# A change to a kernel

A Trainium2 kernel in Tile. Each change is traced through the code before it is run; then its result is given, and at the end why.

## The inputs

From the reference program:

~~~python
D_MODEL = 1024
BATCH = 1
SEQ = 512
DEPTH = 1
N_ATTN_HEADS = 8
HEAD_DIM = 64
ATTN_WIDTH = N_ATTN_HEADS * HEAD_DIM
POOL_WIDTH = D_MODEL - ATTN_WIDTH
POOL_WINDOWS = (2, 4, 8, 16)
N_POOL_GROUPS = len(POOL_WINDOWS)
POOL_GROUP = POOL_WIDTH // N_POOL_GROUPS
IN_WIDTH = 3 * ATTN_WIDTH + POOL_WIDTH
MOBA_BLOCK = 256
MOBA_TOPK = 3
QUERY_CHUNK = 32
D_FF = 4 * D_MODEL
EPS = 1e-6
N_MEM = 256
R_HEAD = 64
R_HEADS = D_MODEL // R_HEAD
R_WIDTH = R_HEADS * R_HEAD
R_LORA_W = 64
R_LORA_A = 64
R_LORA_G = 160
LNX_EPS = 64e-5
N_HEADS = 16
N_KV = 4
N_HG = N_HEADS // N_KV
CMP_BLOCK = 32
CMP_STRIDE = 16
CMP_HIDDEN = 256
SEL_BLOCK = 64
SEL_TOPK = 16
WINDOW = 512
Q_BLOCK = 32
FORCE_SCORE = 1e4
REL_BUCKETS = 32
REL_MAX_DIST = 128
CA_HEADS = 4
CA_HEAD_DIM = D_MODEL // CA_HEADS
D_FF_2 = 2816
CONV_W = 3
NORM_EPS = 1e-6
QK_EPS = 1e-6
RWKV_COLS = 3 * R_WIDTH + R_LORA_W + R_LORA_A + R_LORA_G
NSA_KV = N_KV * HEAD_DIM
GATE_COLS = 2 * D_MODEL
_drawn_inputs = setup_inputs
def setup_inputs(seed=0):
    out = dict(first_inputs(seed))
    for name, value in second_inputs(seed + 1).items():
        if name != "x":
            out[name + "_2"] = value
    return out
def setup_inputs(seed=0):
    import zlib
    import numpy as np
    out = dict(_drawn_inputs(seed))
    spreads = {}
    factors = {'norm_mix': 3.377,
     'pool_scale': 4.211,
     'norm_mlp': 2.721,
     'rel_bias_2': 195.312,
     'norm_mix_2': 4.297,
     'rwkv_w2_2': 4.836,
     'rwkv_a0_2': 4.141,
     'rwkv_kk_2': 44.296,
     'rwkv_ka_2': 5.61,
     'rwkv_lnx_w_2': 64.0,
     'rwkv_lnx_b_2': 64.0,
     'nsa_q_gain_2': 26.073,
     'nsa_k_gain_2': 26.021,
     'cmp_pe_k_2': 8.0,
     'cmp_pe_v_2': 26.664,
     'norm_cross_2': 8.0,
     'norm_mem_2': 8.0,
     'ca_q_gain_2': 8.0,
     'ca_k_gain_2': 8.0,
     'norm_ffn_2': 28.702,
     'ffn_conv_b_2': 38.498}
    for name, (base, spread) in spreads.items():
        noise = np.random.default_rng([zlib.crc32(name.encode()), seed]).standard_normal(out[name].shape)
        drawn = base * np.exp(spread * noise) if base else spread * noise
        out[name] = __import__('jax').numpy.asarray(drawn.astype(out[name].dtype))
    for name, factor in factors.items():
        out[name] = (out[name] * factor).astype(out[name].dtype)
    return out
~~~

## The kernel

This version passes the check below. Parts that the changes do not touch are left out, as marked.

~~~python
from contextlib import ExitStack, contextmanager
import numpy as np
import concourse.bass as bass
import concourse.tile as tile
from concourse import mybir
F32 = mybir.dt.float32
F32R = mybir.dt.float32r
I32 = mybir.dt.int32
AF = mybir.ActivationFunctionType
OP = mybir.AluOpType
AX = mybir.AxisListType
PSUM = bass.MemoryType.PSUM
T = 512
D = 1024
EPS = 1e-6
BIG = 1e30
EM = float(np.exp(-0.5))
def vec_layout():
    cols, n = {}, 0
    for name, k in [("norm_mix", 8), ("norm_mlp", 8), ("norm_final", 8), ("pool_scale", 4),
                    ("norm_mix_2", 8), ("mu", 27), ("w0", 8), ("a0", 8), ("kk", 8), ("ka", 8),
                    ("rk", 8), ("lnx_w", 8), ("lnx_b", 8), ("q_gain", 1), ("k_gain", 3),
                    ("norm_cross", 8), ("norm_mem", 8), ("ca_q_gain", 2), ("ca_k_gain", 2),
                    ("norm_ffn", 8), ("conv", 66), ("conv_b", 22)]:
        cols[name] = n
        n += k
    return cols, n
VC, NV = vec_layout()
class Gen:
    def __init__(self, tc, A, out, ctx):
        self.tc, self.nc, self.A, self.out, self.ctx = tc, tc.nc, A, out, ctx
        self.n = 0
        self.sx = ""
        self.turn, self.bd, self.pools, self.right = {}, {}, [], []
    def pool(self, name, bufs, **k):
        return self.ctx.enter_context(self.tc.tile_pool(name=name, bufs=bufs, **k))
    def f(self, tag="f", dt=F32, shape=(128, T)):
        self.n += 1
        for t in (tag + self.sx, tag, "f" + self.sx, "f"):
            for pool, bufs in self.pools[::-1]:
                if t in bufs:
                    return pool.tile(list(shape), dt, name=f"{tag}_{self.n}", tag=t, bufs=bufs[t])
    def weave(self, *streams):
        live = [[0.0, i, n, g, c] for i, (n, g, c) in enumerate(streams)]
        while live:
            for s in sorted(live, key=lambda s: s[:2]):
                self.sx = s[2]
                try:
                    w = next(s[3])
                except StopIteration:
                    live.remove(s)
                    break
                if w is not None:
                    s[0] += w / s[4]
                    break
        self.sx = ""
    def run(self, gen):
        for _ in gen:
            pass
    def open_r(self, **bufs):
        c = self.tc.tile_pool(name=f"r{self.n}", bufs=1, side="right", reuse_waits="tile")
        p = c.__enter__()
        self.pools.insert(0, (p, bufs))
        self.right.append(c)
        return p
    def close_r(self):
        self.right.pop().__exit__(None, None, None)
        del self.pools[0]
    def open_x(self, **bufs):
        self.xp = self.open_r(**bufs)
        return [self.xtile(k, F32) for k in range(8)]
    def xtile(self, k, dt):
        self.n += 1
        return self.xp.tile([128, T], dt, name=f"x{k}_{self.n}", tag=f"x{k}", bufs=1)
    def reserve(self, **widths):
        for t, w in widths.items():
            self.f(t, shape=(128, w))
    def const(self, name, shape, dt=F32):
        return self.pools[-1][0].tile(list(shape), dt, name=name, tag=name, bufs=1)
    def ps(self, tag):
        self.n += 1
        tag = tag + self.sx if tag + self.sx in self.banks else tag
        tags = self.banks[tag]
        self.turn[tag] = self.turn.get(tag, -1) + 1
        t = tags[self.turn[tag] % len(tags)]
        return self.pp.tile([128, 512], F32, name=f"ps{tag}_{self.n}", tag=t, bufs=1)
    def vec(self, name, i=0):
        c = VC[name] + i
        return self.vt[:, c:c + 1]
    @contextmanager
    def phase(self, name, **bufs):
        with self.tc.tile_pool(name=name, bufs=1, reuse_waits="tile") as p:
            self.pools.append((p, bufs))
            yield
            self.pools.pop()
    def setup(self):
        nc, A = self.nc, self.A
# ... lines 98 to 102 left out
        self.vt = self.cp.tile([128, NV], F32, name="vt")
        self.zer = self.cp.tile([1, 128], F32R, name="zer")
        self.nc.vector.memset(self.zer.bitcast(F32), 0.0)
        self.ident = self.cp.tile([128, 128], F32, name="ident")
        self.ones = self.cp.tile([128, 128], F32, name="ones")
        self.blk = self.cp.tile([128, 2, 64], F32, name="blk")
# ... lines 109 to 111 left out
    def rsqrt(self, dst, x, n):
        v = self.nc.vector
        m = x.shape[0]
        h = self.f("sm", shape=(128, 32))[:m, :n]
        t = self.f("sm", shape=(128, 32))[:m, :n]
        v.tensor_scalar(dst.bitcast(I32), x.bitcast(I32), 1, None, op0=OP.logical_shift_right)
        v.tensor_scalar(dst.bitcast(I32), dst.bitcast(I32), -1.0, float(0x5F3759DF), op0=OP.mult, op1=OP.add)
        v.tensor_scalar(h, x, -0.5, None, op0=OP.mult)
        for _ in range(3):
            v.tensor_tensor(t, dst, dst, OP.mult)
            v.tensor_tensor(t, t, h, OP.mult)
            v.scalar_tensor_tensor(dst, t, 1.5, dst, OP.add, OP.mult)
    def split(self, src, tag="act", scale=None):
        nc = self.nc
        h, l = self.f(tag, F32R), self.f(tag, F32R)
        if scale is None:
            nc.scalar.copy(h, src)
            nc.vector.tensor_tensor(l, src, h.bitcast(F32), OP.subtract)
        else:
            nc.scalar.activation(h, src, AF.Copy, scale=scale)
            nc.vector.scalar_tensor_tensor(l, src, scale, h.bitcast(F32), OP.mult, OP.subtract)
        return h, l
# ... lines 134 to 158 left out
    def bcast(self, col, n=T, tag="f"):
        nc = self.nc
        p = self.ps("n")
        for i in range(n // 128):
            nc.tensor.transpose(p[:, i * 128:(i + 1) * 128], col[:, i:i + 1].to_broadcast([128, 128]), self.ident)
        r = self.f(tag)
        nc.scalar.copy(r[:, :n], p[:, :n])
        return r
    def wload(self, src, n):
        ws = self.f("ws", shape=(128, 1024))
        self.nc.sync.dma_start(ws[:, :n], src)
        return ws
    def wsplit(self, src, n, ws=None):
        nc = self.nc
        if ws is None:
            ws = self.wload(src, n)
        wh, wl = self.f("wh", F32R, (128, 1024)), self.f("wl", F32R, (128, 1024))
        nc.scalar.copy(wh[:, :n], ws[:, :n])
        nc.vector.tensor_tensor(wl[:, :n], ws[:, :n], wh[:, :n].bitcast(F32), OP.subtract)
        return wh, wl
    def gemm(self, *a, **k):
        self.run(self.gemm_g(*a, **k))
    def gemm_g(self, W, tiles, acts, evac, k0=0, n=T):
        nc = self.nc
        K = len(acts)
# ... lines 184 to 197 left out
    def gemm_tok(self, *a, **k):
        self.run(self.gemm_tok_g(*a, **k))
    def gemm_tok_g(self, W, acts, evac, toks=4, ws=None):
        nc = self.nc
        K = len(acts)
        ps = []
# ... lines 204 to 221 left out
    def q_stack(self, q, par, scale):
        nc = self.nc
        st = self.f("qst", F32R)
        a = slice(64 * par, 64 * par + 64)
        b = slice(64 - 64 * par, 128 - 64 * par)
        nc.scalar.activation(st[a], q[a], AF.Copy, scale=scale)
        nc.vector.scalar_tensor_tensor(st[b], q[a], scale, st[a].bitcast(F32), OP.mult, OP.subtract)
        return st
    def k_stack(self, k, par):
        t = self.f("ld")
        for b in range(2):
            self.nc.sync.dma_start(t[64 * b:64 * b + 64], k[64 * par:64 * par + 64])
        return self.split(t, tag="kst")
    def attend(self, qst, kst, bias, V, o, first, last, gate=None):
# ... lines 236 to 239 left out
        P = []
# ... lines 241 to 271 left out
    def o_evac(self, O, o, par):
        nc = self.nc
        a = slice(64 * par, 64 * par + 64)
        b = slice(64 - 64 * par, 128 - 64 * par)
        t = self.f("ot")
        nc.scalar.copy(t[a], o[b])
        nc.vector.tensor_tensor(O[a], o[a], t[a], OP.add)
    def v_evac(self, VT, p, heads, rcol):
        nc = self.nc
        src = p[:, :heads * 64].rearrange("p (h d) -> p h d", d=64)
        dst = VT.rearrange("p (h s d) -> p h s d", s=2, d=64)
        nc.scalar.activation(dst[:, :, 0], src, AF.Copy, scale=rcol)
        nc.vector.scalar_tensor_tensor(dst[:, :, 1], src, rcol, dst[:, :, 0].bitcast(F32), OP.mult, OP.subtract)
    def xsplit(self, x, gain):
        xs = []
        for k in range(8):
            h, l, g = self.f("xh", F32R), self.f("xl", F32R), self.vec(gain, k)
            self.nc.scalar.activation(h, x[k], AF.Copy, scale=g)
            self.nc.vector.scalar_tensor_tensor(l, x[k], g, h.bitcast(F32), OP.mult, OP.subtract)
            xs.append((h, l))
        return xs
    def block1(self):
        nc, A = self.nc, self.A
# ... lines 295 to 310 left out
        def evac_res(t, p):
            nc.vector.tensor_tensor(x[t], p, x[t], OP.add)
# ... lines 313 to 316 left out
        def evac_last(t, p):
            evac_res(t, p)
            s = acc[0] if t == 0 else self.f("sq")
            nc.scalar.activation(s, x[t], AF.Square)
            if t == 0:
                nc.vector.tensor_scalar(acc[1], s, gf2[:, 0:1], None, op0=OP.mult)
            else:
                nc.vector.scalar_tensor_tensor(acc[1], s, gf2[:, t:t + 1], acc[1], OP.mult, OP.add)
                nc.vector.tensor_tensor(acc[0], acc[0], s, OP.add)
# ... lines 326 to 332 left out
                def evac_up(t, p):
                    a = self.f("f")
                    nc.scalar.activation(a, p, AF.Relu)
                    nc.vector.tensor_tensor(a, a, rs2, OP.mult)
                    nc.scalar.activation(a, a, AF.Square)
                    hid.append(self.split(a, tag="act" if t % 16 < 8 else "hid"))
# ... lines 339 to 343 left out
            def others():
                yield from self.cross_v()
                yield from self.cross_k([3])
# ... lines 347 to 349 left out
    def mixer1(self, x, xs, cat, inv, wp, ws):
        nc, A = self.nc, self.A
        VT, col = {}, []
        def evac_v(i):
            def ev(t, p):
                if not col:
                    col.append(self.norm_stats(x))
                VT[i, t] = self.f("VT", F32R)
                self.v_evac(VT[i, t], p, 4, col[0][:, t:t + 1])
            return ev
# ... lines 360 to 368 left out
        def evac(t, p):
            q = self.f("qk")
            nc.vector.tensor_tensor(q, p, rs, OP.mult)
            qk[t] = q
        def pairs():
            for pr in range(4):
                while 4 + pr not in qk:
                    yield None
                O = self.f("o")
# ... lines 378 to 409 left out
        def rest():
            yield from self.gemm_g(A["w_qku"], [2, 6, 3, 7], xs, evac)
            yield from self.gemm_g(A["w_qku"], range(8, 12), xs, evac_u)
        self.weave(("", pairs(), 48.0), ("", rest(), 30.0))
    def block2(self, x, acc, xs):
        nc, V = self.nc, self.nc.vector
# ... lines 416 to 426 left out
        self.colf = self.cp.tile([128, 4], F32, name="colf")
# ... lines 428 to 445 left out
    def shifted(self, p, mu):
        nc = self.nc
        y = self.f("rkv")
        nc.scalar.activation(y, p, AF.Copy, scale=self.mu1[:, mu:mu + 1])
        nc.vector.scalar_tensor_tensor(y[:, 1:], p[:, :T - 1], self.vec("mu", mu), y[:, 1:], OP.mult, OP.add)
        return y
    def rwkv_consts(self):
        nc, A = self.nc, self.A
# ... lines 454 to 467 left out
        nc.vector.memset(self.lead[:, 0:520:65], 1.0)
    def head_stats(self, sq, scale, eps, floor=None):
        nc = self.nc
        p = self.ps("n")
# ... lines 472 to 487 left out
        nc, V, S = self.nc, self.nc.vector, self.nc.scalar
# ... lines 489 to 511 left out
    def rwkv_fronts(self, xs):
        for pr in range(8):
            yield from self.rwkv_front(pr, xs, pr % 2, pr // 2)
            if pr % 2:
                self.rwkv_solve(pr // 2)
                yield 1.0
    def rwkv_state(self):
        nc, A = self.nc, self.A
        self.rp = self.pools[-1][0]
        zero = lambda n, w: self.const(n, [128, w])
        self.yr = [zero(f"yr{i}", 1024).rearrange("p (h c t) -> p h c t", h=2, c=8) for i in range(2)]
        self.ne, self.et = (zero(n, 512).rearrange("p (c t) -> p c t", c=4) for n in ("ne", "et"))
        for t in (self.yr[0][:64], self.yr[1][:64], self.ne, self.et):
            nc.gpsimd.memset(t, 0.0)
        self.cen = self.const("cen", [128, 64])
        nc.sync.dma_start(self.cen, A["cen"])
        self.decay = self.const("decay", [128, 8, 2, 8])
    def rwkv_backs(self):
        for h in range(2):
            self.nc.sync.dma_start(self.decay[64:, :, h], self.decd[:, 64 * h:64 * h + 64].rearrange("r k c -> k r c"))
        ops = yield from self.rwkv_operands(0)
        last = iter(())
        for pr in range(8):
            out = {}
            def operands():
                if pr < 7:
                    out["ops"] = yield from self.rwkv_operands(pr + 1)
            live = [self.rwkv_chain(pr, out, *ops), operands(), last]
            while live:
                for g in list(live):
                    try:
                        yield next(g)
                    except StopIteration:
                        live.remove(g)
            last = self.rwkv_finish(pr, *out["y"])
            ops = out.get("ops")
        yield from last
    def rwkv_front(self, pr, xs, j, b):
        nc, A, V, S = self.nc, self.A, self.nc.vector, self.nc.scalar
        z = {}
        def evac(t, p):
            i = (t - 3) // 8
            z[i] = self.shifted(p, i * 8 + pr)
# ... lines 555 to 557 left out
        wh, wl = self.wsplit(A["w_lora"][pr], 512)
        S.copy(wh[64:96, 384:512], wl[64:96, 384:512].bitcast(F32))
        st = self.st
        def lora(n, s):
            p = self.ps("a")
            nc.tensor.matmul(p, wh[:, s:s + 128], st[n], start=True, stop=False)
            nc.tensor.matmul(p, wl[:, s:s + 128], st[n], start=False, stop=True)
            return p
# ... lines 566 to 591 left out
        sq = self.f("f")
        S.activation(sq, k, AF.Square, scale=self.vec("kk", pr))
# ... lines 594 to 597 left out
        S.activation(f, tha, AF.Identity, bias=self.half[:, 24 + pr:25 + pr], scale=self.half[:, 16 + pr:17 + pr])
        V.tensor_tensor(k, k, f, OP.mult)
        V.scalar_tensor_tensor(tha, tha, 1.0, kn, OP.add, OP.mult)
        AR = self.f("ar", shape=(128, 1024)).rearrange("p (e c t) -> p e c t", e=2, t=64)
# ... lines 602 to 604 left out
        KB = self.f("kb", shape=(128, 1024)).rearrange("p (c e t) -> p c e t", c=8, e=2)
# ... lines 606 to 609 left out
        TA, TR = (self.f("lt", shape=(128, 1024)).rearrange("p (h c t) -> p h c t", h=2, c=8) for _ in range(2))
        for h in range(2):
            hs = slice(64 * h, 64 * h + 64)
            for q in range(2):
                p = self.ps("a").rearrange("p (c e t) -> p c e t", c=4, e=2)
                for c in range(4):
                    nc.tensor.matmul(p[:, c], KB[hs, 4 * q + c].rearrange("p e t -> p (e t)"), AR[hs, :, 4 * q + c],
                                     start=True, stop=True)
                for e, X in enumerate((TA, TR)):
                    V.tensor_tensor(X[:, h, 4 * q:4 * q + 4], p[:, :, e],
# ... lines 620 to 626 left out
        p = self.ps("a")
        nc.tensor.matmul(p, self.blk.rearrange("p a b -> p (a b)"), r, start=True, stop=True)
        V.tensor_tensor(v, v, p, OP.mult)
        nc.sync.dma_start(self.vgd[pr, 2], v)
        yield 3.0
    def rwkv_solve(self, b):
        nc, V = self.nc, self.nc.vector
# ... lines 634 to 639 left out
        Y = self.f("ys").rearrange("p (c s) -> p c s", s=32)
        pr = self.f("yp")
        nc.sync.dma_start(Y, self.A["y0"])
        for t in range(1, 32):
# ... lines 644 to 651 left out
    def rwkv_operands(self, pr):
        nc, V, S = self.nc, self.nc.vector, self.nc.scalar
        j, b = pr % 2, pr // 2
        dma = nc.sync.dma_start
        tags = iter(("bk",) * 3 if j else ("ws", "wh", "wl"))
        big = lambda t: self.f(t, shape=(128, 1024)).rearrange("p (h c t) -> p h c t", h=2, c=8)
        fl = lambda a: a.rearrange("p h c t -> p (h c t)")
        KB = self.f("kb", shape=(128, 1024)).rearrange("p (c n) -> p c n", c=8)
        dma(KB.rearrange("p c n -> p (c n)"), self.kbd[pr])
        v = self.f("v")
        dma(v, self.vgd[pr, 0])
        L1, L3, L4 = big(next(tags)), big(next(tags)), big(next(tags))
        VS, VU, YR = big("vs"), big("vu"), self.yr[j]
        Y0, Y1, X0 = (self.f("yc", shape=(128, 128)).rearrange("p (c s) -> p c s", s=32) for _ in range(3))
        src = self.ydr[b].rearrange("(j k n) r s -> j k r n s", j=2, k=2)[j]
        for k in range(2):
            r = slice(32 * k, 32 * k + 32)
            dma(YR[r].rearrange("p h c t -> p (h c) t")[:, :, r], src[k])
        ta = self.tad[pr].rearrange("p (h c t) -> p h c t", h=2, c=8)
        for g in range(4):
# ... lines 672 to 676 left out
        for h in range(2):
            a = slice(64 * h, 64 * h + 64)
            dma(YR[64:, h], self.vgd[pr, 7][a].rearrange("p (c t) -> p c t", c=8))
            dma(L1[64:, h], self.vgd[pr, 6][a].rearrange("p (c t) -> p c t", c=8))
        dma(fl(L1)[:64], self.tad[pr][:64])
        dma(fl(L4), self.trd[pr])
        V.transpose(X0, Y0)
        yield 1.0
        for h in range(2):
            p = self.ps("a")
            for c in range(8):
                a = slice(64 * h, 64 * h + 64)
                nc.tensor.transpose(p[:, 64 * c:64 * c + 64], KB[a, c], self.ident[a, a])
            S.copy(L3[:, h].rearrange("p c t -> p (c t)"), p)
            yield 0.9
        for h in range(2):
            p = self.ps("a")
            for c in range(8):
                a = slice(64 * h, 64 * h + 64)
                nc.tensor.matmul(p[:64, 64 * c:64 * c + 64], v[a, 64 * c:64 * c + 64], self.cen[a], start=True, stop=True)
            S.copy(VS[:64, h].rearrange("p c t -> p (c t)"), p[:64])
            yield 0.9
        dma(fl(VU)[:64], fl(VS)[:64])
        p = self.ps("a").rearrange("p (c t) -> p c t", c=4)
        for c in range(4):
            nc.tensor.matmul(p[:, c, :32], self.ne[:, c], X0[:, c], start=True, stop=True)
        for g in range(4):
            r = slice(32 * g, 32 * g + 32)
            S.copy(self.et[r, :, r], p[r, :, :32])
        p = self.ps("a").rearrange("p (c t) -> p c t", c=4)
        for c in range(4):
            nc.tensor.matmul(p[:, c, :32], self.et[:, c], Y1[:, c], start=True, stop=True)
        for g in range(4):
            r = slice(32 * g, 32 * g + 32)
            S.copy(YR[:32, g // 2, g % 2::2, 32:], p[r, :, :32])
        yield 2.0
        return L1, L3, L4, VS, VU, YR
    def rwkv_chain(self, pr, out, L1, L3, L4, VS, VU, YR):
        nc, V, S = self.nc, self.nc.vector, self.nc.scalar
        Y = self.f("y", shape=(128, 1024)).rearrange("p (c n) -> p c n", c=8)
        for c in range(8):
            p = self.ps("b").rearrange("p (e h t) -> p e h t", e=4, h=2)[:64]
            n = 128 if c else 64
            for h in range(2):
                nc.tensor.matmul(p[:, 0, h], L1[:n, h, c], VS[:n, h, c], start=True, stop=True)
            rhs = self.f("rh", shape=(128, 128)).rearrange("p (h t) -> p h t", h=2)[:64]
            S.copy(rhs, p[:, 0])
            for h in range(2):
                nc.tensor.matmul(p[:, 1, h], YR[:64, h, c], rhs[:, h], start=True, stop=True)
            V.tensor_copy(VU[64:, :, c], p[:, 1])
            if c < 7:
                for h in range(2):
                    nc.tensor.matmul(p[:, 2, h], L3[:, h, c], VU[:, h, c], start=True, stop=True)
                d = self.decay[64:, pr, :, c:c + 1].to_broadcast([64, 2, 64])
                S2 = VS[64:, :, c + 1]
                if c == 0:
                    V.tensor_tensor(S2, p[:, 2], d, OP.mult)
                else:
                    V.tensor_tensor(S2, p[:, 2], VS[64:, :, c], OP.add)
                    V.tensor_tensor(S2, S2, d, OP.mult)
            if c % 4 == 0:
                yp = self.ps("o").rearrange("p (c h v) -> p c h v", c=4, h=2)[:64]
            for h in range(2):
                y = yp[:, c % 4, h]
                nc.tensor.matmul(y, L4[:, h, c], VU[:, h, c], start=True, stop=c == 0)
                if c:
                    nc.tensor.matmul(y, YR[64:, h, c], VS[64:, h, c], start=False, stop=True)
            if c % 4 == 3:
                S.copy(Y[:64, c - 3:c + 1].rearrange("p c n -> p (c n)"), yp.rearrange("p c h v -> p (c h v)"))
            yield 1.2
        g, bv = self.f("vgb"), self.f("vgb")
        nc.sync.dma_start(g, self.vgd[pr, 1])
        nc.sync.dma_start(bv, self.vgd[pr, 2])
        out["y"] = Y[:64], g, bv
    def rwkv_finish(self, pr, Y, g, bv):
        nc, V, S = self.nc, self.nc.vector, self.nc.scalar
        sq = self.f("y", shape=(128, 1024))[:64]
        S.activation(sq, Y.rearrange("p c n -> p (c n)"), AF.Square)
        st = self.f("sm", shape=(128, 32))[:64]
        ms, col = st[:, 0:16], st[:, 16:32]
        V.tensor_reduce(ms, sq.rearrange("p (g v) -> p g v", v=64), AX.X, OP.add)
        V.tensor_scalar(ms, ms, 1.0 / 64, 64e-5, op0=OP.mult, op1=OP.add)
        self.rsqrt(col, ms, 16)
        Yv = Y.rearrange("p c (h v) -> p (c h) v", h=2)
        V.tensor_tensor(Yv, Yv, col[:, :, None].to_broadcast([64, 16, 64]), OP.mult)
        yield 1.0
        p = self.ps("a")
        for c in range(8):
            nc.tensor.transpose(p[:, 64 * c:64 * c + 64], Y[:, c], self.ident[:64, :64])
        y = self.f("yo")
        S.activation(y, p, AF.Identity, bias=self.vec("lnx_b", pr), scale=self.vec("lnx_w", pr))
        V.tensor_tensor(y, y, bv, OP.add)
        V.tensor_tensor(y, y, g, OP.mult)
        nc.sync.dma_start(self.yrd[pr], y)
        if "y_r" in self.dbg:
            nc.sync.dma_start(self.dbg["y_r"][pr * 128:(pr + 1) * 128], y)
        yield 2.2
    def projections(self, xs):
        nc, A, S = self.nc, self.A, self.nc.scalar
        W = A["w_in2"]
        def plain(t, p):
            z = self.f("f")
            S.copy(z, p)
            nc.gpsimd.dma_start(self.kvd[t - 35], z)
        yield from self.gemm_g(W, range(35, 39), xs, plain)
        yield from self.nsa_compressed()
        def normed(t, p):
            gain = self.vec("q_gain") if t < 35 else self.vec("k_gain", 1 if t < 41 else 2)
            z = self.head_norm(p, gain)
            nc.gpsimd.dma_start(self.qd[t - 27] if t < 35 else self.kvd[t - 35], z)
        yield from self.gemm_g(W, range(39, 43), xs, normed)
        for gp in range(2):
            def evac_v(t, p):
                z = self.f("f")[:, :256]
                S.copy(z, p)
                nc.gpsimd.dma_start(self.vd[gp, t], z)
            yield from self.gemm_tok_g(A["w_vsw"][gp], xs, evac_v)
        yield from self.gemm_g(W, range(27, 35), xs, normed)
    def merge_gates(self, xs, tiles):
        def evac(t, p):
            z = self.f("f")
            self.nc.scalar.activation(z, p, AF.Tanh, scale=0.5)
            self.nc.gpsimd.dma_start(self.zmd[t - 43], z)
        yield from self.gemm_g(self.A["w_in2"], tiles, xs, evac)
    def nsa_consts(self):
        nc, A = self.nc, self.A
        tab = self.const("tab", [32, 16])
        nc.sync.dma_start(tab, A["rel"])
        for n, w, dst in (("f", 1056, self.gfd), ("r", 640, self.grd)):
            for c in range(0, w, 512):
# ... lines 807 to 810 left out
                p = self.ps("b")[:16, :m]
                nc.tensor.matmul(p, tab, oh, start=True, stop=True)
                nc.vector.scalar_tensor_tensor(mk, p, -1.0, mk, OP.mult, OP.add)
                if n == "f":
                    nc.sync.dma_start(dst[:, c:c + m], mk)
                else:
                    nc.sync.dma_start(dst[:, :, c:c + m], mk[:, None].to_broadcast([16, 128, m]))
        gt = self.f("f")
# ... lines 819 to 826 left out
        nc, A, V, S = self.nc, self.A, self.nc.vector, self.nc.scalar
# ... lines 828 to 861 left out
    def head_norm(self, p, gain):
        nc = self.nc
        z = self.f("f")
        nc.scalar.activation(z, p, AF.Square)
        rn = self.head_stats(z, 1.0 / 64, EPS)
        nc.scalar.copy(z, rn)
        nc.vector.scalar_tensor_tensor(z, p, gain, z, OP.mult, OP.mult)
        return z
    def nsa(self):
        nc, A, V, S = self.nc, self.A, self.nc.vector, self.nc.scalar
        for gp in range(2):
            yield from self.nsa_groups(gp, *self.cmp)
    def nsa_compressed(self):
        nc, A, V, S = self.nc, self.A, self.nc.vector, self.nc.scalar
        k = lambda n, w: self.rp.tile([128, w], F32R, name=n, tag=n, bufs=1)
        self.cmp = kc2, vc = (k("kch", 128), k("kcl", 128)), k("vc", 512).rearrange("p (g s d) -> p g s d", g=4, s=2)
        self.gt = self.rp.tile([128, 4, 48], F32, name="gt", tag="gt", bufs=1)
# ... lines 879 to 882 left out
        def load(i):
            t = self.f("src")
            nc.sync.dma_start(t, self.kvd[i])
            return t
# ... lines 887 to 891 left out
        kc, sq = self.f("f")[:, :128], self.f("f")[:, :128]
# ... lines 893 to 914 left out
        yield 1.0
    def norm_col(self, sq):
        nc = self.nc
        n = sq.shape[0]
        p = self.ps("n")
        nc.tensor.matmul(p[:, 0:1], sq, self.ones[:n, :1], start=True, stop=True)
        ms, col = self.f("sm", shape=(128, 32))[:, :1], self.f("col", shape=(128, 8))
        nc.vector.tensor_scalar(ms, p[:, 0:1], 1.0 / n, EPS, op0=OP.mult, op1=OP.add)
        self.rsqrt(col[:, :1], ms, 1)
        return col
    def nsa_groups(self, gp, kc, vc):
        nc, A, V, S = self.nc, self.A, self.nc.vector, self.nc.scalar
        kst = {}
        for br in (1, 2):
            for par in range(2):
                kst[br, par] = self.k_stack(self.kvd[2 + 2 * br + gp], par)
        VT = self.f("vt", F32R, (128, 4 * 4 * 128)).rearrange("p (t k n) -> p t k n", t=4, k=4)
        for t2 in range(2):
            z = self.f("ld").rearrange("p (t k d) -> p t k d", t=2, d=64)
            for t in range(2):
                nc.sync.dma_start(z[:, t].rearrange("p k d -> p (k d)"), self.vd[gp, 2 * t2 + t])
# ... lines 936 to 938 left out
        for gl in range(2):
            g = 2 * gp + gl
            qst = {}
            for i in range(2):
                q = self.f("ld")
                nc.sync.dma_start(q, self.qd[2 * g + i])
                for par in range(2):
                    qst[2 * i + par] = self.q_stack(q, par, -0.125)
            cb = self.f("ld")
            nc.sync.dma_start(cb, bass.AP(tensor=self.gfd.tensor, offset=self.gfd.offset + 4 * g * 1056 + 513,
                                          ap=[[1056, 4], [-16, 32], [1, 512]]))
# ... lines 950 to 954 left out
            for h in range(4):
                for i in range(2):
                    nc.tensor.matmul(ps, kz[:, i, 96 - 32 * h:224 - 32 * h], qst[h], start=h + i == 0, stop=h + i == 4)
            V.tensor_tensor(cb, ps, cb, OP.add)
            ps = self.ps("b")
# ... lines 960 to 978 left out
            for i in range(4):
                nc.tensor.transpose(ps[:, i * 128:i * 128 + 128], e[:, i * 128:i * 128 + 128], self.ident)
            pc = self.split(ps, tag="pc")
            yield 6.0
            O = None
            for h in range(4):
                hd = 4 * g + h
                par = h % 2
                if par == 0:
                    O = self.f("o")
                bias = self.f("bias")
                nc.sync.dma_start(bias, bass.AP(tensor=self.grd.tensor, offset=self.grd.offset + hd * 128 * 640 + 127,
                                                ap=[[639, 128], [1, 512]]))
                o = self.ps("o")
                hs = slice(32 * h, 32 * h + 32)
                for i in range(2):
                    nc.tensor.matmul(o, vc[hs, g].rearrange("p s d -> p (s d)"), pc[i][hs], start=i == 0, stop=False)
                for br in (1, 2):
                    kv = 2 * (br - 1) + gl
                    self.attend(qst[h], kst[br, gl], bias, lambda j: VT[:, j, kv], o,
                                False, br == 2, gate=self.gt[:, :, 3 * hd + br])
                    yield 3.6
                self.o_evac(O, o, par)
                if par == 1:
                    pr = hd // 2
                    nc.sync.dma_start(self.ynd[pr], O)
                    if "y_n" in self.dbg:
                        nc.sync.dma_start(self.dbg["y_n"][pr * 128:(pr + 1) * 128], O)
    def branch(self, W, src, gates, dst, tags=("act",) * 8, f="f", gb="gb"):
        nc, V = self.nc, self.nc.vector
        y = []
        for k in range(8):
            t = self.f(f)
            nc.sync.dma_start(t, src[k])
            if tags[k] == "act":
                y.append(self.split(t))
            else:
                hl = self.f(tags[k], F32R, (128, 1024))
                h, l = hl[:, :512], hl[:, 512:]
                nc.scalar.copy(h, t)
                V.tensor_tensor(l, t, h.bitcast(F32), OP.subtract)
                y.append((h, l))
        def evac(n, p):
            g = self.f(gb)
            nc.sync.dma_start(g, self.zmd[gates + n])
            V.scalar_tensor_tensor(g, g, 1.0, p, OP.add, OP.mult)
            dst(n, g)
        yield from self.gemm_g(W, range(8), y, evac)
    def mix(self):
        nc, A, V = self.nc, self.A, self.nc.vector
        mg = []
        def merge(n, g):
            t = self.f("gb")
            nc.sync.dma_start(t, self.brd[n])
            V.tensor_tensor(g, g, t, OP.add)
            mg.append(self.split(g, tag="act", scale=0.5))
        self.run(self.branch(A["w_br_n"], self.ynd, 8, merge))
        x = self.open_x()
        for k in range(8):
            nc.sync.dma_start(x[k], self.x2d[k])
        rs = self.bcast(self.colf)
        for k in range(8):
            V.scalar_tensor_tensor(x[k], x[k], self.vec("norm_final", k), rs, OP.mult, OP.mult)
            if "first" in self.dbg:
                nc.sync.dma_start(self.dbg["first"][k * 128:(k + 1) * 128], x[k])
        def evac_res(t, p):
            V.tensor_tensor(x[t], p, x[t], OP.add)
            if "h1" in self.dbg:
                nc.sync.dma_start(self.dbg["h1"][t * 128:(t + 1) * 128], x[t])
# ... lines 1048 to 1050 left out
        nc, A, V, S = self.nc, self.A, self.nc.vector, self.nc.scalar
# ... lines 1052 to 1068 left out
    def cross_k(self, heads):
        nc, A, V, S = self.nc, self.A, self.nc.vector, self.nc.scalar
        for h in heads:
            ms, col, rs = self.mem
            z = []
            def evac(t, p):
                a = self.f("cz")[:, :256]
                V.tensor_tensor(a, p[:, :256], rs[:, :256], OP.mult)
                z.append(a)
            yield from self.gemm_g(A["w_cak"], [2 * h, 2 * h + 1], ms, evac, n=256)
            rn = self.bcast(self.norm_stats(z, n=256, d=256), n=256, tag="cz")
            for i in range(2):
# ... lines 1081 to 1083 left out
    def cross_v(self):
        nc, A, V, S = self.nc, self.A, self.nc.vector, self.nc.scalar
        ms, col, rs = self.mem
        for h in range(4):
            def evac_v(t, p):
                a = self.f("cz")[:, :256]
                S.activation(a, p, AF.Copy, scale=col[:, t:t + 1])
                nc.sync.dma_start(self.cvd[t, h // 2, :, 256 * (h % 2):256 * (h % 2) + 256], a)
            yield from self.gemm_tok_g(A["w_cav"][h], ms, evac_v, toks=2)
    def cross(self):
        nc, A, V, S = self.nc, self.A, self.nc.vector, self.nc.scalar
        x = self.x
        K, VX = [], {}
# ... lines 1097 to 1102 left out
        for i in range(2):
            for j in range(2):
                t = self.f("f")
                nc.sync.dma_start(t, self.cvd[j, i])
                VX[i, j] = self.split(t)
        xs = [self.split(x[k], scale=self.vec("norm_cross", k)) for k in range(8)]
        rs = self.bcast(self.norm_stats(x))
        acts = []
        for h in range(4):
            z = []
            def evac(t, p):
                a = self.f("f")
                V.tensor_tensor(a, p, rs, OP.mult)
                z.append(a)
# ... lines 1117 to 1119 left out
            for i in range(2):
                V.scalar_tensor_tensor(z[i], z[i], self.vec("ca_q_gain", i), rn, OP.mult, OP.mult)
                q.append(self.split(z[i], scale=-1.0 / 16))
            st = self.f("sm", shape=(128, 32))
            m, s, r = st[:, 0:4], st[:, 4:8], st[:, 8:12]
            P = []
            for i in range(4):
# ... lines 1127 to 1133 left out
                pt = self.f("f")[:, :256]
                S.activation(pt, ps, AF.Exp, bias=m[:, i:i + 1], scale=-1.0, accum_out=s[:, i:i + 1])
                V.reciprocal(r[:, i:i + 1], s[:, i:i + 1])
                V.tensor_scalar(pt, pt, r[:, i:i + 1], None, op0=OP.mult)
                P.append(pt)
            pt = []
            for j in range(2):
                ps = self.ps("b")
                for i in range(4):
                    nc.tensor.transpose(ps[:, i * 128:i * 128 + 128], P[i][:, j * 128:j * 128 + 128], self.ident)
                pt.append(self.split(ps))
            for d in range(2):
                o = self.ps("o")
                c = 256 * (h % 2) + 128 * d
                ops = [(VX[h // 2, j][a][:, c:c + 128], pt[j][b]) for j in range(2) for a, b in ((0, 0), (0, 1), (1, 0))]
                for n, (a, b) in enumerate(ops):
                    nc.tensor.matmul(o, a, b, start=n == 0, stop=n == 5)
                acts.append(self.split(o))
        def evac_res(t, p):
            V.tensor_tensor(x[t], p, x[t], OP.add)
            if "h2" in self.dbg:
                nc.sync.dma_start(self.dbg["h2"][t * 128:(t + 1) * 128], x[t])
        self.gemm(A["w_cao"], range(8), acts, evac_res)
    def ffn(self):
        nc, A, V, S = self.nc, self.A, self.nc.vector, self.nc.scalar
        x = self.x
        xs = [self.split(x[k], scale=self.vec("norm_ffn", k)) for k in range(8)]
        rs = self.bcast(self.norm_stats(x))
        hid = []
        for n in range(22):
            def evac_a(t, p):
                a, y, u = self.f("f"), self.f("f"), self.f("f")
                V.tensor_tensor(a, p, rs, OP.mult)
                S.activation(y, a, AF.Identity, bias=self.vec("conv_b", n), scale=self.vec("conv", 44 + n))
                V.scalar_tensor_tensor(y[:, 1:], a[:, :T - 1], self.vec("conv", 22 + n), y[:, 1:], OP.mult, OP.add)
                V.scalar_tensor_tensor(y[:, 2:], a[:, :T - 2], self.vec("conv", n), y[:, 2:], OP.mult, OP.add)
                S.activation(u, y, AF.Tanh, scale=0.5)
                V.scalar_tensor_tensor(u, u, 1.0, y, OP.add, OP.mult)
                V.tensor_tensor(u, u, rs, OP.mult)
                hid.append(u)
            self.gemm(A["w_fup"], [n], xs, evac_a)
            def evac_b(t, p):
                V.tensor_tensor(hid[n], hid[n], p, OP.mult)
                hid[n] = self.split(hid[n], scale=0.5)
            self.gemm(A["w_fup"], [22 + n], xs, evac_b)
        def evac_out(t, p):
            y = self.f("f")
            V.tensor_tensor(y, p, x[t], OP.add)
            nc.sync.dma_start(self.out[t * 128:(t + 1) * 128], y)
        self.gemm(A["w_fdn"], range(8), hid, evac_out)
def emit(tc, A, out, dbg={}):
    nc = tc.nc
    with ExitStack() as ctx:
        g = Gen(tc, A, out, ctx)
        g.dbg = dbg
        scr = lambda n, s: setattr(g, n, nc.dram_tensor(n, s, F32, kind="Internal").ap())
        for n, s in dict(x2d=(8, 128, T), yrd=(8, 128, T), ynd=(8, 128, T), gtd=(128, T), gfd=(16, 1056),
                         grd=(16, 128, 640), adr=(4, 2, 4, 8, 32, 32), ydr=(4, 64, 32, 32), decd=(8, 128, 8), kbd=(8, 128, 1024), trd=(8, 128, 1024), tad=(8, 128, 1024), vgd=(8, 8, 128, T),
                         kvd=(8, 128, T), qd=(8, 128, T), vd=(2, 4, 128, 256), zmd=(16, 128, T), brd=(8, 128, T),
                         ckd=(8, 128, 256), cvd=(2, 2, 128, T)).items():
            scr(n, s)
        g.setup()
        with g.phase("b1", act=16, f=3, sq=4, rs=3):
            xs = g.block1()
        g.banks = {"g": "01", "g_p": "23", "a": "45", "n": "6", "n_p": "7", "b": "67"}
        g.close_r()
        with g.phase("rec"):
            g.rwkv_state()
            with g.phase("pa1", f=7, src_p=2, blk=2, cw=2, lt=3, kb=1, rkv=6, ar=1, cum=2, cx=1, ys=1, yp=1, f_p=4, cx_p=1, ws_p=2, wh_p=2, wl_p=2, **{"as": 1}):
                g.rwkv_consts()
                g.reserve(rkv=512, f=512, cum=520, cx=512, ar=1024, kb=1024, lt=1024, ys=512, yp=512, src_p=512, blk=1024,
                          cw=1024, cx_p=512, f_p=512, ws_p=1024, wh_p=1024, wl_p=1024, **{"as": 1024})
                g.run(g.rwkv_low(xs))
                def others():
                    yield from g.projections(xs)
                    yield from g.merge_gates(xs, range(43, 59))
                g.weave(("", g.rwkv_fronts(xs), 240.0), ("_p", others(), 200.0))
            g.close_r()
            g.banks = {"a": "01", "b": "23", "n": "2", "o": "4", "a_b": "5", "b_b": "6", "o_b": "7", "g_b": "56"}
            with g.phase("pa2", f=4, ld=3, qst=6, kst=8, p=8, pt=4, bias=2, pc=2, kz=2, o=2, ot=1, vt=1,
                         kb=2, v=2, bk=3, vs=2, vu=2, yc=6, vgb=4, y=3, yo=1, rh=2):
                g.reserve(kb=1024, v=512, vs=1024, vu=1024, yc=128, rh=128, ld=512, kst=512, vt=2048, qst=512, f=512, pc=512, bias=512)
                def put(n, y):
                    nc.sync.dma_start(g.brd[n], y)
                def right():
                    yield from g.rwkv_backs()
                    yield from g.branch(A["w_br_r"], g.yrd, 0, put, "kb kb vs vu bk bk bk y".split(), "vgb", "vgb")
                g.weave(("", g.nsa(), 190.0), ("_b", right(), 240.0))
        g.banks = {"g": "01", "n": "2", "a": "34", "b": "56", "o": "7"}
        with g.phase("tail", act=60, f=16, gb=3):
            g.mix()
            g.cross()
            g.ffn()
        g.close_r()
def packw(W):
    K, N = W.shape
    return np.ascontiguousarray(W.reshape(K // 128, 128, N // 128, 128).transpose(2, 1, 0, 3)).reshape(N // 128, 128, K)
def tokw(W):
    K, N = W.shape
    return np.ascontiguousarray(W.reshape(K // 128, 128, N).transpose(1, 0, 2)).reshape(128, K // 128 * N)
def bucket_table(dist):
    first = list(range(17)) + [19, 21, 24, 27, 31, 35, 40, 46, 52, 59, 67, 77, 87, 99, 113]
    b = np.searchsorted(first, np.maximum(dist, 0), side="right") - 1
    oh = (b[None, :] == np.arange(32)[:, None]) & (dist >= 0)[None]
    return oh.astype(np.float32), np.tile(np.where(dist < 0, BIG, 0.0).astype(np.float32), (16, 1))
def constants():
    c = {}
    p = np.arange(128)[:, None]
    col = np.arange(512)[None, :]
    dist = p + 384 - col
    c["alibi"] = np.where(dist >= 0, dist, BIG * 512).astype(np.float32)
# ... lines 1245 to 1252 left out
    c["cen"] = (np.tile(np.eye(64), (2, 1)) - 1.0 / 64).astype(np.float32)
# ... lines 1254 to 1261 left out
def layout(inp):
# ... lines 1263 to 1272 left out
    vec = np.zeros((128, NV), np.float32)
    def put(name, arr):
        arr = np.asarray(arr).reshape(-1, 128)
        vec[:, VC[name]:VC[name] + arr.shape[0]] = arr.T
    put("norm_mix", g["norm_mix"][0])
    put("norm_mlp", g["norm_mlp"][0])
    put("norm_final", g["norm_final"])
    put("norm_mix_2", g["norm_mix_2"][0])
    mu = g["rwkv_mu_2"][0]
    put("mu", np.concatenate([mu, np.zeros(96, np.float32)]))
    for n, m in [("w0", "w0"), ("a0", "a0"), ("kk", "kk"), ("ka", "ka"), ("rk", "rk"), ("lnx_w", "lnx_w"), ("lnx_b", "lnx_b")]:
        put(n, g[f"rwkv_{m}_2"][0])
    w = g["w_in_2"][0]
    n0 = 3360
# ... lines 1287 to 1304 left out
    put("q_gain", np.tile(g["nsa_q_gain_2"][0], 2))
    put("k_gain", np.tile(g["nsa_k_gain_2"][0][:, None], (1, 2, 1)))
# ... lines 1307 to 1311 left out
    a["c2"] = np.ascontiguousarray(np.concatenate([k2, k2, v2], 1).reshape(2, 128, 192))
    a["w_br_r"] = packw(g["w_branch_rwkv_2"][0])
    a["w_br_n"] = packw(g["w_branch_nsa_2"][0])
    a["w_mix"] = packw(g["w_mix_out_2"][0])
# ... lines 1316 to 1323 left out
    for n in ("norm_cross", "norm_mem", "norm_ffn", "ca_q_gain", "ca_k_gain"):
        put(n, g[n + "_2"][0])
    put("conv", g["ffn_conv_2"][0])
    put("conv_b", g["ffn_conv_b_2"][0])
    put("pool_scale", g["pool_scale"][0])
    a["vec"] = vec
    return a
def kernel(**inputs):
    import concourse.bacc as bacc
    from concourse.bass_utils import run_bass_kernel_spmd
    arrays = layout(inputs)
    nc = bacc.Bacc("TRN2", target_bir_lowering=False, num_devices=1)
    A = {k: nc.dram_tensor("in_" + k, v.shape, F32, kind="ExternalInput").ap() for k, v in arrays.items()}
    out = nc.dram_tensor("out_0", (D, T), F32, kind="ExternalOutput").ap()
    with tile.TileContext(nc) as tc:
        emit(tc, A, out)
    r = run_bass_kernel_spmd(nc, [{"in_" + k: v for k, v in arrays.items()}], core_ids=[0])
    return np.ascontiguousarray(r.results[0]["out_0"].T)[None]
~~~

## The check

Each version is built for the chip and then run in the instruction-level simulator with its race detector on. The run must end, and the outputs must be finite and agree with the reference within bounds. A version can fail by a data race, a semaphore race, a deadlock, NaN or inf, wrong values, a read of memory that it has not written, or a refusal by the build. The simulator fills memory that was never written with NaN and refuses most reads of bytes that still belong to an earlier tile. Tile gives a tile its slot at its first write; tiles of one tag take their slots in the order in which the code first writes them, while other ready work may be reordered; a deadlock over slots is found when the kernel is built.

## Change 1, to the kernel above

~~~diff
--- before.py
+++ after.py
@@ -713,44 +713,48 @@
         return L1, L3, L4, VS, VU, YR
     def rwkv_chain(self, pr, out, L1, L3, L4, VS, VU, YR):
         nc, V, S = self.nc, self.nc.vector, self.nc.scalar
-        Y = self.f("y", shape=(128, 1024)).rearrange("p (c n) -> p c n", c=8)
-        for c in range(8):
+        Yt = self.f("y", shape=(128, 1280))
+        Y = Yt[:64].rearrange("p (c n) -> p c n", c=10)
+        for c in range(9):
             p = self.ps("b").rearrange("p (e h t) -> p e h t", e=4, h=2)[:64]
+            if c:
+                for h in range(2):
+                    nc.tensor.matmul(p[:, 0, h], L4[:, h, c - 1], VU[:, h, c - 1], start=True, stop=c == 1)
+                    if c > 1:
+                        nc.tensor.matmul(p[:, 0, h], YR[64:, h, c - 1], VS[64:, h, c - 1], start=False, stop=True)
+            if c == 8:
+                S.copy(Y[:, 7], p[:, 0].rearrange("p h t -> p (h t)"))
+                break
             n = 128 if c else 64
             for h in range(2):
-                nc.tensor.matmul(p[:, 0, h], L1[:n, h, c], VS[:n, h, c], start=True, stop=True)
-            rhs = self.f("rh", shape=(128, 128)).rearrange("p (h t) -> p h t", h=2)[:64]
-            S.copy(rhs, p[:, 0])
+                nc.tensor.matmul(p[:, 1, h], L1[:n, h, c], VS[:n, h, c], start=True, stop=True)
+            r = 8 + c % 2
+            if c:
+                S.copy(Y[:, c - 1:r + 1:r + 1 - c], p[:, 0:2].rearrange("p e h t -> p e (h t)"))
+            else:
+                S.copy(Y[:, r], p[:, 1].rearrange("p h t -> p (h t)"))
+            rhs = Y[:, r].rearrange("p (h t) -> p h t", h=2)
             for h in range(2):
-                nc.tensor.matmul(p[:, 1, h], YR[:64, h, c], rhs[:, h], start=True, stop=True)
-            V.tensor_copy(VU[64:, :, c], p[:, 1])
+                nc.tensor.matmul(p[:, 2, h], YR[:64, h, c], rhs[:, h], start=True, stop=True)
+            V.tensor_copy(VU[64:, :, c], p[:, 2])
             if c < 7:
                 for h in range(2):
-                    nc.tensor.matmul(p[:, 2, h], L3[:, h, c], VU[:, h, c], start=True, stop=True)
+                    nc.tensor.matmul(p[:, 3, h], L3[:, h, c], VU[:, h, c], start=True, stop=True)
                 d = self.decay[64:, pr, :, c:c + 1].to_broadcast([64, 2, 64])
                 S2 = VS[64:, :, c + 1]
                 if c == 0:
-                    V.tensor_tensor(S2, p[:, 2], d, OP.mult)
+                    V.tensor_tensor(S2, p[:, 3], d, OP.mult)
                 else:
-                    V.tensor_tensor(S2, p[:, 2], VS[64:, :, c], OP.add)
+                    V.tensor_tensor(S2, p[:, 3], VS[64:, :, c], OP.add)
                     V.tensor_tensor(S2, S2, d, OP.mult)
-            if c % 4 == 0:
-                yp = self.ps("o").rearrange("p (c h v) -> p c h v", c=4, h=2)[:64]
-            for h in range(2):
-                y = yp[:, c % 4, h]
-                nc.tensor.matmul(y, L4[:, h, c], VU[:, h, c], start=True, stop=c == 0)
-                if c:
-                    nc.tensor.matmul(y, YR[64:, h, c], VS[64:, h, c], start=False, stop=True)
-            if c % 4 == 3:
-                S.copy(Y[:64, c - 3:c + 1].rearrange("p c n -> p (c n)"), yp.rearrange("p c h v -> p (c h v)"))
             yield 1.2
         g, bv = self.f("vgb"), self.f("vgb")
         nc.sync.dma_start(g, self.vgd[pr, 1])
         nc.sync.dma_start(bv, self.vgd[pr, 2])
-        out["y"] = Y[:64], g, bv
-    def rwkv_finish(self, pr, Y, g, bv):
+        out["y"] = Yt, g, bv
+    def rwkv_finish(self, pr, Yt, g, bv):
         nc, V, S = self.nc, self.nc.vector, self.nc.scalar
-        sq = self.f("y", shape=(128, 1024))[:64]
+        Y, sq = Yt[:64, :1024].rearrange("p (c n) -> p c n", c=8), Yt[64:, :1024]
         S.activation(sq, Y.rearrange("p c n -> p (c n)"), AF.Square)
         st = self.f("sm", shape=(128, 32))[:64]
         ms, col = st[:, 0:16], st[:, 16:32]
@@ -1211,13 +1215,13 @@
             g.close_r()
             g.banks = {"a": "01", "b": "23", "n": "2", "o": "4", "a_b": "5", "b_b": "6", "o_b": "7", "g_b": "56"}
             with g.phase("pa2", f=4, ld=3, qst=6, kst=8, p=8, pt=4, bias=2, pc=2, kz=2, o=2, ot=1, vt=1,
-                         kb=2, v=2, bk=3, vs=2, vu=2, yc=6, vgb=4, y=3, yo=1, rh=2):
-                g.reserve(kb=1024, v=512, vs=1024, vu=1024, yc=128, rh=128, ld=512, kst=512, vt=2048, qst=512, f=512, pc=512, bias=512)
+                         kb=2, v=2, bk=3, vs=2, vu=2, yc=6, vgb=4, y=2, yo=1):
+                g.reserve(kb=1024, v=512, vs=1024, vu=1024, yc=128, ld=512, kst=512, vt=2048, qst=512, f=512, pc=512, bias=512)
                 def put(n, y):
                     nc.sync.dma_start(g.brd[n], y)
                 def right():
                     yield from g.rwkv_backs()
-                    yield from g.branch(A["w_br_r"], g.yrd, 0, put, "kb kb vs vu bk bk bk y".split(), "vgb", "vgb")
+                    yield from g.branch(A["w_br_r"], g.yrd, 0, put, "kb kb vs vu bk bk bk bk".split(), "vgb", "vgb")
                 g.weave(("", g.nsa(), 190.0), ("_b", right(), 240.0))
         g.banks = {"g": "01", "n": "2", "a": "34", "b": "56", "o": "7"}
         with g.phase("tail", act=60, f=16, gb=3):
~~~

### Trace

1. The hunks, in order.
 - `rwkv_chain` head: the `y` tile grows from 1024 to 1280 columns and is viewed as `c=10` blocks of 128 on partitions 0-63. The loop runs 9 trips instead of 8.
 - Chain body: the output matmuls of chunk c-1 move into `p[:, 0]` of trip c. The `L1` product moves to `p[:, 1]`, the `YR` product to `p[:, 2]` and the `L3` product to `p[:, 3]`. `rhs` becomes block `8 + c % 2` of Y. Tag `rh` and the `ps("o")` tile (bank 7, tag `o_b`) go away.
 - `rwkv_finish`: `sq` is now `Yt[64:, :1024]` instead of a new `y` tile.
 - `pa2`: `y=3` becomes `y=2`, and `rh` is dropped from both the phase and the reserve.
 - `branch` tags: the eighth changes from `y` to `bk`.

2. Strided copy `Y[:, c - 1:r + 1:r + 1 - c]`.
 - At c=1, r=9: start 0, stop 10, step 9, giving blocks 0 and 9.
 - At c=4, r=8: start 3, stop 9, step 5, giving 3 and 8.
 - At c=6, r=8: start 5, stop 9, step 3, giving 5 and 8.
 - At c=7, r=9: start 6, stop 10, step 3, giving 6 and 9.
 - The count is always two. The source `p[:, 0:2]` is [64, 2, 128], so the shapes agree.
 - Trip 0 copies only `p[:, 1]` to block 8. Trip 8 copies `p[:, 0]` to block 7 and breaks. Blocks 0 to 7 are therefore all written before the finish.

3. Does the copy of `p[:, 0:2]` read unwritten PSUM?
 - For c >= 1, both h of `p[:, 0]` are written by the `L4` matmuls, and both h of `p[:, 1]` by `L1`. At c=0 `p[:, 0]` is neither written nor read.
 - `p` is [64, 4, 2, 64], which is 512 fp32, one bank.
 - This closes by `if c:` guarding both the writes and the wider read.

4. Accumulation in one bank.
 - The Trainium skill's PSUM page says a starting matmul clears the written bits of the whole bank over its quadrants, so an open group must not be interrupted.
 - Trip c=2: h=0 issues `L4` with start=True and stop=False, then `YR` with start=False, directly after. Only then does h=1 start. `L1`, `YR` and `L3` come later, each with start=True, when the groups of `p[:, 0]` are finished.
 - Clearing touches bits and not data, so the finished sums survive. `stop=c == 1` matches the trip with no second matmul.

5. Operands of the delayed output.
 - At trip c it reads `VU[:, h, c - 1]`, whose upper half was written by `V.tensor_copy(VU[64:, :, c], p[:, 2])` one trip earlier and whose lower half came by DMA.
 - It reads `VS[64:, h, c - 1]` only for c-1 >= 1. `S2` wrote block 1 in trip 0, and block 7 in trip 6.
 - At c=8 the operands are index 7, inside the 8 blocks. `YR[64:]` comes from the DMA of `self.vgd[pr, 7]`.
 - All of these are tracked tile accesses, and the sums equal the old ones.

6. The alternating `rhs` block.
 - Trip c+2 overwrites the block that trip c's `YR[:64]` matmuls read. Same-tile write-after-read dependences cover this. PE reads `rhs` at partitions 0-63 and `YR[:64]` also at 0-63, as both operands of one matmul need.
 - The removed `rh` and `ps("o")` took their slot waits with them. Nothing else in the chain uses those names.

7. Bank 6.
 - `b_b` has the single tag 6, so trip c+1's `p` waits for the last reader of trip c's `p`: the `S2` op, or the `VU` copy at c=7.
 - Trip c+1's first matmul needs `VU` of trip c, and none of trip c's readers needs trip c+1. There is no cycle.

8. `rwkv_finish`.
 - The activation reads partitions 0-63 and writes 64-127 of the same tile, from disjoint bytes. `V.tensor_reduce` reads `sq` at 64 and writes `ms` at 0, with one tensor input, so the two-input quadrant rule does not apply.
 - `Yt[64:, :1024]` is fully written before the reduce.

9. Are two `y` slots enough for the chains?
 - Chain pr+1 takes the second while `rwkv_finish(pr)` uses the first. Chain pr+2 is traced after that finish has ended, because the `while live` loop drains both. No third live tile is needed.
 - Bytes per partition: before, 3 × 4096 + 2 × 512 = 13312. After, 2 × 5120 = 10240. Space shrinks.

10. The `branch` tags.
 - The list is now `kb kb vs vu bk bk bk bk`. In stream `_b`, `self.f("bk", ...)` tries `bk_b`, then finds `bk` in `pa2` with `bk=3`, which the diff leaves alone.
 - Tally against slots: `kb` 2 of 2, `vs` 1 of 2, `vu` 1 of 2, `bk` 4 of 3. Before the change it was `bk` 3 of 3 and `y` 1 of 3.

11. Can the fourth `bk` reuse the first one's slot?
 - Trip k=4 takes the first `bk` tile, k=5 the second, k=6 the third. Each is written by `nc.scalar.copy(h, t)` and kept in `y.append((h, l))`.
 - At k=7 the first write is again `nc.scalar.copy(h, t)`. It needs a slot, so one of the tiles of k=4, 5 or 6 must have had its last reader.
 - The earlier users of the tag, L1, L3 and L4 of pr=7 (j=1), do release theirs. They free exactly the three slots that k=4 to 6 take.

12. Who reads the tile of k=4?
 - Its last readers are the matmuls of `self.gemm_g(W, range(8), y, evac)`, traced after the loop over k has ended. The inner lines of `gemm_g` are left out, but `K = len(acts)` is 8, and `W` is `packw` of a 1024-row matrix, so each of the 8 output tiles sums over all 8 acts.
 - Could PE finish all reads of y[4] before y[7] exists? `g_b` gives two banks, 5 and 6. Output tile 0 cannot be evacuated without the y[7] term, so its bank is not freed. Output tile 2 needs that bank, and its read of y[4] has to wait.
 - So the release of y[4] waits for output tile 0, which waits for y[7], which waits for a `bk` slot. The same holds for y[5] and y[6]. The cycle has no exit.

13. Does anything dissolve the cycle?
 - Reordering ready work does not help, because the fourth `bk` write is not ready. `reuse_waits="tile"` still waits on accessors of the earlier tile. No other pool supplies `bk` ahead of `pa2`, which is the last pool pushed.
 - The lookup would fall to another tag only if `bk` were absent, which it is not.

14. Weighing. The rewritten chain closes on indices, written bits, operands and slots. The one fault is four simultaneously live `bk` tiles over three slots, certain on every schedule and found while the kernel is built, before any value is computed. The forecast is a deadlock over slots.

Verdict before the run: it deadlocks (chance of passing: 3 in 100).

### Result

The version deadlocked.

~~~text
DeadlockException: Deadlock detected!
Tile ws_2837_14133 (needed by I-14134, InstDMACopy from kernel.py::169) is waiting for a slot of tag 'ws' of pool 'weights' (bufs=2); all of that tag's slots are held by ws_2782_13917, ws_2811_14029.
Tile wh_2783_13919 (needed by I-13921, InstTensorCopy from kernel.py::176) is waiting for a slot of tag 'wh' of pool 'weights' (bufs=2); all of that tag's slots are held by wh_2727_13701, wh_2757_13815.
Tile bk_2724_13695 (needed by I-13696, InstTensorCopy from kernel.py::1022) is waiting for a slot of tag 'bk' of pool 'pa2' (bufs=3); all of that tag's slots are held by bk_2718_13680, bk_2720_13685, bk_2722_13690.
Tile vgb_2814_14059 (needed by I-14060, InstDMACopy from kernel.py::1027) is waiting for a slot of tag 'vgb' of pool 'pa2' (bufs=4); all of that tag's slots are held by vgb_2723_13693, vgb_2729_13729, vgb_2759_13843, vgb_2785_13947.
If the tiles on a line above must be live at the same time, raise bufs= for their tag or give some of them another tag.
  line 1342, in kernel: with tile.TileContext(nc) as tc:
~~~

## Trying a fix

Steps 10 to 12 found it: `bk_2724_13695` is the fourth `bk` tile, while `bk_2718_13680`, `bk_2720_13685` and `bk_2722_13690` hold all three slots. The eighth tag needs a free slot. `y` supplies one without the 4096 bytes that `bk=4` costs.

~~~diff
--- before.py
+++ after.py
@@ -1222,5 +1222,5 @@
                 def right():
                     yield from g.rwkv_backs()
-                    yield from g.branch(A["w_br_r"], g.yrd, 0, put, "kb kb vs vu bk bk bk bk".split(), "vgb", "vgb")
+                    yield from g.branch(A["w_br_r"], g.yrd, 0, put, "kb kb vs vu bk bk bk y".split(), "vgb", "vgb")
                 g.weave(("", g.nsa(), 190.0), ("_b", right(), 240.0))
         g.banks = {"g": "01", "n": "2", "a": "34", "b": "56", "o": "7"}
~~~

The tally becomes `bk` 3 of 3 and `y` 1 of 2. The branch runs after `yield from last`, so both chain tiles have their last readers traced and none depends on the branch. The 1024-column tile fits the 1280-column slot, and `pa2` keeps its size. What remains is a second fault in the rewritten chain or in the shared `Yt`, whose values were never run; steps 2 to 9 make that unlikely. Chance of passing: 93 in 100.

The patched version passed the check.

The run confirms that the eighth act fits in `y` and that the rewritten chain gives right values under the check; the patched version was not run on a chip. The patch cures the fault and gives up only the move of that tag to `bk`. The eighth act now waits for a `y` slot that a chain tile held, but its own data comes through `self.yrd` from the finishes that last read those tiles, so this wait holds back nothing that was free to run. Raising `bk` to 4 in `pa2` is another place to mend, untested, and would bring the space counted in step 9 to 14336 bytes, above the earlier 13312.

## Why change 1 failed

The rule comes from the message and the code: tiles that one consumer keeps live at once under one tag may not outnumber its `bufs`. Before the change the eighth act was tagged `y`, whose three slots were free of live chain tiles once `yield from last` had ended, so the three `bk` slots had to hold three acts and no more.

On a chip. The build stops while the instructions are being ordered, so no program exists and nothing reaches a chip.

The trace in hindsight. The forecast was right, and by the reported cause. Steps 10 to 12 decided it and hold. Step 12 leaned on the left-out inner lines of `gemm_g` for the sum over all acts; the holders in the message agree. The patched version keeps the strided copy, the delayed `L4` matmuls, `sq` in `Yt[64:]` and `y=2`, and it passed, so the conclusion of steps 2 to 9 stands under the check.

To carry over. When a change moves a tile to another tag or lowers a tag's `bufs`, count per tag the tiles that one consumer keeps live together, here the eight acts of a matmul sum, against that tag's slots.
